# A change to a kernel

A Trainium2 kernel in raw Bass. Each change is traced through the code before it is run; then its result is given, and at the end why.

## The inputs

From the reference program:

~~~python
D_MODEL = 1024
BATCH = 1
SEQ = 512
DEPTH = 2
PLE_DIM = 256
EPS = 1e-6
A_GROUPS = 8
A_WIDTH = D_MODEL
CONV_WIDTH = 3
B_GROUPS = 8
B_WIDTH = D_MODEL
B_GDIM = B_WIDTH // B_GROUPS
B_CHUNK = 128
EVEN_IN = 4 * A_WIDTH + 3 * B_WIDTH
EVEN_MIX = A_WIDTH + B_WIDTH
EVEN_SPLITS = [A_WIDTH, 2 * A_WIDTH, 3 * A_WIDTH, 4 * A_WIDTH,
               4 * A_WIDTH + B_WIDTH, 4 * A_WIDTH + 2 * B_WIDTH]
C_HEADS = 8
C_DQK = D_MODEL // C_HEADS
C_DV = 2 * D_MODEL // C_HEADS
C_QK = C_HEADS * C_DQK
C_WIDTH = C_HEADS * C_DV
C_CHUNK = 128
ODD_IN = 2 * C_QK + 3 * C_WIDTH + 2 * C_HEADS
ODD_SPLITS = [C_QK, 2 * C_QK, 2 * C_QK + C_WIDTH, 2 * C_QK + 2 * C_WIDTH, 2 * C_QK + 3 * C_WIDTH]
N_EVEN = (DEPTH + 1) // 2
N_ODD = DEPTH // 2
kernel_name = 'hybrid_conv_gmlp_mlstm_trunk'
_drawn_inputs = setup_inputs
def setup_inputs(seed: int = 0) -> dict:
    key = jax.random.key(seed)
    ks = jax.random.split(key, 20)
    def nrm(k, shape, scale):
        return scale * jax.random.normal(k, shape, jnp.float32)
    f_bias = jnp.linspace(3.0, 6.0, C_HEADS, dtype=jnp.float32)
    b_if = jnp.concatenate([nrm(ks[16], (N_ODD, C_HEADS), 0.1),
                            f_bias[None, :] + nrm(ks[17], (N_ODD, C_HEADS), 0.1)], axis=-1)
    return {
        'x': nrm(ks[0], (BATCH, SEQ, D_MODEL), 1.0),
        'p': nrm(ks[1], (DEPTH, BATCH, SEQ, PLE_DIM), 1.0),
        'pre_g': 1.0 + nrm(ks[2], (DEPTH, D_MODEL), 0.02),
        'post_g': 1.0 + nrm(ks[3], (DEPTH, D_MODEL), 0.02),
        'ple_g': 1.0 + nrm(ks[4], (DEPTH, D_MODEL), 0.02),
        'w_ple': nrm(ks[5], (DEPTH, PLE_DIM, D_MODEL), PLE_DIM ** -0.5),
        'w_ple_gate': nrm(ks[6], (DEPTH, D_MODEL, D_MODEL), D_MODEL ** -0.5),
        'even_w_in': nrm(ks[7], (N_EVEN, D_MODEL, EVEN_IN), D_MODEL ** -0.5),
        'even_conv_w': nrm(ks[8], (N_EVEN, CONV_WIDTH, A_WIDTH), CONV_WIDTH ** -0.5),
        'even_ln_g': 1.0 + nrm(ks[9], (N_EVEN, B_WIDTH), 0.02),
        'even_ln_b': nrm(ks[10], (N_EVEN, B_WIDTH), 0.02),
        'even_w_s': nrm(ks[11], (N_EVEN, B_GROUPS, B_CHUNK, B_CHUNK), B_CHUNK ** -0.5),
        'even_b_s': nrm(ks[12], (N_EVEN, B_CHUNK, B_GROUPS), 0.1),
        'even_w_out': nrm(ks[13], (N_EVEN, EVEN_MIX, D_MODEL), EVEN_MIX ** -0.5),
        'odd_w_in': nrm(ks[14], (N_ODD, D_MODEL, ODD_IN), D_MODEL ** -0.5),
        'odd_b_if': b_if,
        'odd_mh_g': 1.0 + nrm(ks[15], (N_ODD, C_HEADS, C_DV), 0.02),
        'odd_w_out': nrm(ks[18], (N_ODD, C_WIDTH, D_MODEL), C_WIDTH ** -0.5),
    }
def setup_inputs(seed=0):
    import zlib
    import numpy as np
    out = dict(_drawn_inputs(seed))
    spreads = {}
    factors = {'ple_g': 28.867, 'even_ln_g': 15.351, 'even_ln_b': 15.567, 'odd_mh_g': 26.342}
    for name, (base, spread) in spreads.items():
        noise = np.random.default_rng([zlib.crc32(name.encode()), seed]).standard_normal(out[name].shape)
        drawn = base * np.exp(spread * noise) if base else spread * noise
        out[name] = __import__('jax').numpy.asarray(drawn.astype(out[name].dtype))
    for name, factor in factors.items():
        out[name] = (out[name] * factor).astype(out[name].dtype)
    return out
~~~

## The kernel

This version passes the check below. Parts that the changes do not touch are left out, as marked.

~~~python
import concourse.bass as bass
from concourse import mybir
F32 = mybir.dt.float32
F32R = mybir.dt.float32r
ACT = mybir.ActivationFunctionType
ALU = mybir.AluOpType
P = 128
SEQ = 512
D = 1024
TILES = SEQ // P
KD = D // P
PLE = 256
WIDE = 2048
HEADS = 8
# ... lines 15 to 23 left out
ORDER = (1, 5, 6, 3, 2, 7, 4)
L_PLACE = {p: k for k, p in enumerate(ORDER)}
L_PLACE[21] = L_PLACE[3]
# ... lines 27 to 114 left out
SLOT_END = slot_ends()
# ... lines 116 to 119 left out
def trunk(nc, x, p_in, slots, gif_w, g_rows, ln_rows, w_mix, b_mix, conv_w, gate_bias, head_g, out):
    base = (nc.sbuf_base + 63) // 64 * 64
    KB = 1024
    def region(at, *spec):
        made = []
        for name, shape, dtype in spec:
            size = 4
            for n in shape[1:]:
                size *= n
            made.append(nc.alloc_sbuf_tensor_at(name, shape, dtype, offset=at))
            at += (size + 31) // 32 * 32
        assert at <= nc.sbuf_usable_end, at
        return made
    W_AT = base
    R_AT = W_AT + 48 * KB
    L_AT = R_AT + 40 * KB
    H_AT = L_AT + 64 * KB
    SCALED_AT = H_AT + 16 * KB
    SQUARE_AT = SCALED_AT + 8 * KB
    Y_AT = SQUARE_AT + 4 * KB
    SMALL_AT = Y_AT + 32 * KB
    (ident, sums, rstds, conv_sb, head_g_sb, bias_sb, minus_half, eps_tile, b_tok, bn_out, bn_mv,
     sc, mask, den, rcp, rcp2, msq, fac, ssn, sel, num) = region(
# ... lines 143 to 149 left out
    NUM_AT = SMALL_AT + 512 + 256 + 256 + 96 + 64 + 4 * 32 + 192 + 32 + 512 + 512 + 7 * 32
# ... lines 151 to 154 left out
    l_hi, l_lo = region(L_AT, ("l_hi", [P, 7, 4, 2 * P], F32R), ("l_lo", [P, 7, 4, 2 * P], F32R))
    y32, = region(Y_AT, ("y32", [P, 16, SEQ], F32))
    v_even, = region(Y_AT + 16 * KB, ("v_even", [P, 8, TILES, P], F32))
    lefts = [region(Y_AT, ("f11", [P, 4, 2 * P], F32), ("f21", [P, 4, 2 * P], F32),
# ... lines 159 to 161 left out
             + region(L_AT + 28 * KB + 8 * KB, ("f5_odd", [P, 4, 2 * P], F32))]
    g_first, = region(Y_AT + 16 * KB, ("g_first", [P, D], F32))
    s5, wt = region(L_AT + 56 * KB, ("s5", [P, 2, SEQ], F32), ("wt", [P, 8, P], F32))
# ... lines 165 to 171 left out
    y0_lo, = region(L_AT + 28 * KB, ("y0_lo", [P, 14, SEQ], F32R))
    y0_hi_end, = region(L_AT + 56 * KB, ("y0_hi_end", [P, 2, SEQ], F32R))
    raw, = region(R_AT + 24 * KB, ("raw", [P, 2, SLOT], F32))
    x_hi, x_lo = region(Y_AT, ("x_hi", [P, KD, SEQ], F32R), ("x_lo", [P, KD, SEQ], F32R))
# ... lines 176 to 179 left out
    p_lo_odd, y0_lo_end = region(W_AT + 8 * KB * SPARE_RING, ("p_lo_odd", [P, 2, SEQ], F32R),
                                 ("y0_lo_end", [P, 2, SEQ], F32R))
    p_lo_even, p_even = region(NUM_AT, ("p_lo_even", [P, 2, SEQ], F32R), ("p_even", [P, 2, SEQ], F32))
# ... lines 183 to 185 left out
    ple = [region(L_AT + at * KB, (f"ple{t}", [P, D], F32))[0] for t, at in enumerate((12, 20, 40, 48))]
    g_pre, = region(L_AT + 8 * KB, ("g_pre", [P, D], F32))
    v_odd, kw, expo, state01, selm = region(
        H_AT, ("v_odd", [P, TILES, 2, DV + 1], F32), ("kw", [P, 3, 2, P], F32), ("expo", [P, SEQ], F32),
# ... lines 190 to 197 stand in the diff
    q_in, = region(L_AT + 62 * KB, ("q_in", [P, 3, P], F32))
    qk, = region(Y_AT + 24 * KB, ("qk", [P, 4, SEQ], F32))
    rows, = region(Y_AT, ("rows", [8, 8, SEQ], F32))
    def q_tok(j, t):
# ... lines 202 to 206 left out
    R_I, R_F, R_T, R_B, R_C, R_M, R_X, R_ONE = range(8)
    tok_rows, m_prev, decay8, diag = region(
        Y_AT + 16 * KB, ("tok_rows", [8, 3, SEQ], F32), ("m_prev", [8, 8], F32), ("decay8", [8, 4], F32),
        ("diag", [8, 2, 8], F32))
    SC_C, SC_E, SC_W, SC_D = range(4)
    bank = [nc.alloc_psum_tensor(f"bank{b}", [P, SEQ], F32) for b in range(8)]
    sem = nc.alloc_semaphore
# ... lines 214 to 246 left out
    y_ready = sem("y_ready")
    dve_step = sem("dve_step")
    gw_in = sem("gw_in")
    gw_ready = sem("gw_ready")
# ... lines 251 to 259 stand in the diff
    qkt_ready = sem("qkt_ready")
    qk_ready = sem("qk_ready")
    kw_ready = sem("kw_ready")
    r_ready = sem("r_ready")
    isc_ready = sem("isc_ready")
# ... lines 265 to 337 left out
    def wait_slot_used(eng, s):
        kind, value = SLOT_END[s]
        eng.wait_ge(half_used if kind == HALF else product_ready, value)
# ... lines 341 to 368 left out
        first, second = slice(0, 2 * P), slice(2 * P, SEQ)
# ... lines 370 to 378 left out
    def _(sp):
# ... lines 380 to 384 left out
        def row(dst, src, done):
            sp.dma_start(dst[:, :], src.to_broadcast([P, D])).then_inc(done, 16)
        def block_in(u, row, b, landed):
            sp.dma_start(raw7[:, b], slots[4 * u + row]).then_inc(landed, 16)
# ... lines 389 to 391 left out
        for half in range(2):
# ... lines 393 to 458 left out
        def out_fill():
# ... lines 460 to 483 left out
            sp.dma_start(g_raw[:, :, :], gif_w).then_inc(gw_in, 16)
# ... lines 485 to 521 left out
        for half in range(2):
# ... lines 523 to 526 left out
        for half in range(2):
# ... lines 528 to 532 left out
    def _(pool):
        steps = [0]
        def link(ins):
            ins.then_inc(pool_step, 1)
            steps[0] += 1
            pool.wait_ge(pool_step, steps[0])
# ... lines 539 to 557 left out
        def add_in(u, row, b, done):
            pool.dma_start(raw7[:, b], slots[4 * u + row], accum_op=ALU.add).then_inc(done, 16)
# ... lines 560 to 588 left out
        def out_add(h, blk, b, done):
            pool.dma_start(raw7[:, b], slots[out_row(h, blk)], accum_op=ALU.add).then_inc(done, 16)
        def out_sums():
# ... lines 592 to 594 left out
            for h, b in enumerate((BZ, BV)):
# ... lines 596 to 615 left out
        add_in(LEAD, B11, BA, added_in[5])
        pool.wait_ge(w7_lo_ready, split_done(LEAD, 1))
        add_in(LEAD, B12, BX, s6_added)
        for t in range(TILES):
            pre(4 + t)
# ... lines 621 to 629 stand in the diff
            link(pool.tensor_tensor(msq[:, a], msq[:, a], eps_tile[:, 0:4], ALU.add))
            pool.tensor_tensor(msq[:, a], msq[:, a], minus_half[:, 0:4], ALU.pow).then_inc(head_rstd, 1)
        pool.wait_ge(v_raw_in, 32)
        add_in(LEAD, B22, BV, added_in[7])
        for j in range(4):
# ... lines 635 to 650 left out
    def _(act):
        def hi(s):
# ... lines 653 to 655 left out
            for half in range(2):
                c = slice(half * SLOT // 2, (half + 1) * SLOT // 2)
                act.activation(w7_hi[:, slot_ring(s), c], raw[:, r, c], ACT.Copy).then_inc(hi_ready, 1)
        def h_square(e, t, half):
            square_any(h[:, t, half * SEQ:(half + 1) * SEQ], sums[:, 2 * e + half:2 * e + half + 1], pre_sum)
        last = {}
        def square_any(src, dst, done, n=SEQ):
            if last:
                act.wait_ge(last["sem"], last["n"])
            act.activation(square[:, 0:n], src, ACT.Square, scale=float(D) ** -0.5, accum_out=dst).then_inc(done, 1)
            count[id(done)] = count.get(id(done), 0) + 1
            last.update(sem=done, n=count[id(done)])
        count = {}
        def x_high(e, t):
            for q in range(2):
                act.wait_ge(xt_ready, 2 * e + q + 1)
                act.activation(x_hi[:, 4 * q:4 * q + 4, t * P:(t + 1) * P],
                               bank[norm_bank(e // 4, t) + q][:, :].rearrange("p (k c) -> p k c", k=4),
                               ACT.Copy).then_inc(xhi_ready, 1)
        def hi7(g):
# ... lines 676 to 707 left out
            for half in range(2):
# ... lines 709 to 711 left out
                act.activation(w7_hi[:, ring(g), c], raw7[:, source(u, p), c], ACT.Copy).then_inc(w7_hi_ready, 1)
        def first_high(half):
            c = slice(half * SLOT // 2, (half + 1) * SLOT // 2)
            act.wait_ge(w_first[half], 16)
            act.activation(w7_hi[:, ring(0), c], raw7[:, BX, c], ACT.Copy).then_inc(w7_hi_ready, 1)
# ... lines 717 to 722 left out
        def left(ph, t, q, p, full):
            b = bank[left_bank(ph, t) + q]
            at = slice((t % 2) * P, (t % 2 + 1) * P)
            act.wait_ge(first_xt, 8 * ph + 2 * t + q + 1)
            if p:
                act.activation(l_hi[:, L_PLACE[p], :, at], four(b), ACT.Copy).then_inc(lhs_hi[p], 1)
            if full:
                dst = lefts[ph][{11: 0, 21: 1, 12: 2}[full]]
                act.activation(dst[:, :, at], four(b), ACT.Copy).then_inc(full_ready[full], 1)
        def left_sum(ph, p):
            src = lefts[ph][{5: 3, 6: 0, 3: 2, 7: 1}[p]]
# ... lines 734 to 736 left out
            act.activation(l_hi[:, L_PLACE[p]], src[:, :, :], ACT.Copy).then_inc(lhs_hi[p], 1)
        def first_left(t, parts=range(2)):
            at = slice((t % 2) * P, (t % 2 + 1) * P)
            for q in parts:
                p = ((1, 2) if t < 2 else (21, 4))[q]
                act.wait_ge(first_xt, 2 * t + q + 1)
                act.activation(l_hi[:, L_PLACE[p], :, at], four(bank[left_bank(0, t) + q]),
                               ACT.Copy).then_inc(lhs_hi[p], 1)
        def first_full(t):
            at = slice((t % 2) * P, (t % 2 + 1) * P)
            for q, (p, full, dst) in enumerate(((1, 11, 0), (2, 12, 2)) if t < 2 else ((21, 21, 1),)):
                act.wait_ge(lhs_lo[p], t % 2 + 1)
                act.activation(lefts[0][dst][:, :, at], four(bank[left_bank(0, t) + q]),
                               ACT.Copy).then_inc(full_ready[full], 1)
# ... lines 751 to 760 stand in the diff
        first_full(1)
        first_left(2)
        first_full(2)
        first_left(3)
        first_full(3)
        def b_copy(u, tp):
# ... lines 767 to 769 left out
            act.activation(b_of(tp)[:, :], a_of(tp)[:, :], ACT.Copy).then_inc(b_copied, 1)
        def s5_copy(u, tp):
# ... lines 772 to 779 left out
            act.activation(s5[:, tp], c_of(tp)[:, :], ACT.Copy).then_inc(s5_copied, 1)
        def v_copy0(half, tile):
# ... lines 782 to 786 left out
            act.activation(v_even[:, 4 * half:4 * half + 4, tile, :], four(bank[4 * half + tile]),
                           ACT.Copy).then_inc(done, 1)
        def ac_copy(u, p, src, tp):
# ... lines 790 to 794 left out
            act.activation(ac_s[:, tp], src(tp)[:, 0:2 * P], ACT.Copy).then_inc(ac_ready, 1)
# ... lines 796 to 804 left out
        def wide_tanh(u, p, src, tp):
# ... lines 806 to 810 left out
            act.activation(th_b[:, tp], src(tp)[:, :], ACT.Tanh, scale=0.5).then_inc(tanh_ready, 1)
        def conv_copy(n):
# ... lines 813 to 817 left out
            act.activation(y32[:, n], bank[6][:, :], ACT.Copy, scale=conv_sb[:, 2, n:n + 1]).then_inc(tap_ready, 1)
            act.activation(conv_in[:, n % 2, 2:], bank[6][:, :], ACT.Copy).then_inc(conv_ready, 1)
        def mixed(g):
            act.wait_ge(ybt_ready, g + 1)
            act.activation(y32[:, 8 + g], mixt_bank(g)[:, :], ACT.Copy, scale=0.5).then_inc(y32_b, 1)
        def out_high(h, p):
# ... lines 824 to 835 left out
            act.activation(l_hi[:, place], out_raw(h, p), ACT.Copy).then_inc(yhi_ready, 1)
        def y_high(tile):
# ... lines 838 to 842 left out
            act.activation(y0_tiles(tile, 1)[0], y32[:, tile:tile + 1], ACT.Copy).then_inc(yhi_ready, 1)
# ... lines 844 to 892 left out
        def p_high(l):
            for q in range(2):
# ... lines 895 to 897 left out
                act.activation(p_hi[l][:, q, :], p_sb[l][:, q, :], ACT.Copy).then_inc(phi_ready, 1)
# ... lines 899 to 902 left out
        def ple_copy(l, nb, t):
            act.wait_ge(product_ready, N_PLE[l] + PLE_ORDER[l].index((nb, t)) + 1)
            act.activation(ple[t][:, nb * SEQ:(nb + 1) * SEQ], bank[t][:, :], ACT.Copy).then_inc(act_freed, 1)
# ... lines 906 to 1076 left out
        def v_copy(j, tp):
# ... lines 1078 to 1082 left out
            act.activation(v_odd[:, tp, :, 0:DV], c_of(tp)[:, :].rearrange("p (a c) -> p a c", a=2),
                           ACT.Copy).then_inc(c_free, 1)
        def q_copy(j, t):
# ... lines 1086 to 1094 left out
            src, freed = (a_of(tp), a_free) if t < 2 else (b_of(tp), b_free)
            act.activation(q_tok(j, t), src[:, :], ACT.Copy).then_inc(freed, 1)
        def qk_copy(j, t):
            act.wait_ge(qkt_ready, 4 * j + t + 1)
            act.activation(qk[:, :, t * P:(t + 1) * P], four(bank[6 + t % 2]), ACT.Copy).then_inc(qk_ready, 1)
        def weights(j, n):
# ... lines 1101 to 1106 left out
            for a in range(2):
                act.activation(kw[:, n, a], q_tok(j, n)[:, (2 * a + 1) * P:(2 * a + 2) * P], ACT.Copy,
                               scale=sc[:, SC_W, n, 2 * j + a:2 * j + a + 1]).then_inc(kw_ready, 1)
# ... lines 1110 to 1115 left out
        def num_copy(x, n, b):
# ... lines 1117 to 1119 left out
            act.activation(num[:, x % 2, n, :], bank[b][:, 0:DV + 1], ACT.Copy).then_inc(num_copied, 1)
# ... lines 1121 to 1137 left out
            u, tp = 8 + 2 * j, t % 2
            act.wait_ge(prod_done, 2 * STEP[u, 2 if t < 2 else 4] + tp + 1)
            b = a_of(tp) if t < 2 else b_of(tp)
            act.activation(b[:, :], b[:, :], ACT.Tanh, scale=0.5).then_inc(to_ready, 1)
        def y_copy(x, f, b):
# ... lines 1143 to 1148 stand in the diff
            act.wait_ge(gif_act, 1)
            act.activation(rows[:, R_T], rows[:, R_T], ACT.Ln, bias=rows[:, R_ONE, 0:1]).then_inc(gif_act, 1)
        def chunk_decay():
            act.wait_ge(gif_ready, 2)
            act.activation(decay8[:, :], rows[:, R_X].rearrange("p (n t) -> p n t", n=4)[:, :, P - 1], ACT.Exp)\
               .then_inc(gif_act, 1)
        def scales():
            act.wait_ge(rowst_ready, 1)
            for kind, func in ((SC_C, ACT.Copy), (SC_E, ACT.Exp), (SC_W, ACT.Exp)):
                act.activation(sc[:, kind].rearrange("p n h -> p (n h)"), bank[7][:, 32 * kind:32 * kind + 32],
                               func).then_inc(sc_ready, 1)
            act.activation(sc[:, SC_D, 0:2].rearrange("p n h -> p (n h)"), bank[7][:, 96:112], ACT.Copy)\
               .then_inc(sc_ready, 1)
        def odd_tail(q):
# ... lines 1163 to 1170 left out
            if q == 1:
                for n, b in enumerate(LAST_NUM):
# ... lines 1173 to 1183 left out
        left_sum(1, 7)
        for t in range(2):
            q_copy(0, t)
        hi7(TURN + 4)
        for tp in range(2):
# ... lines 1189 to 1194 stand in the diff
        log_decay()
        hi7(TURN + 8)
        def odd_qv(j):
            u = 7 + 2 * j
            x = 2 * j - 2
# ... lines 1200 to 1286 left out
    def _(dve):
        def lo(s):
            r, _ = raw_of(s)
            wait_slot_free(dve, s)
            for half in range(2):
                c = slice(half * SLOT // 2, (half + 1) * SLOT // 2)
                dve.wait_ge(hi_ready, 2 * s + half + 1)
                dve.tensor_tensor(w7_lo[:, slot_ring(s), c], raw[:, r, c], w7_hi[:, slot_ring(s), c].bitcast(F32),
                                  ALU.subtract).then_inc(lo_ready, 1)
        own = {"n": 0}
        def step(ins):
            ins.then_inc(dve_step, 1)
            own["n"] += 1
            dve.wait_ge(dve_step, own["n"])
# ... lines 1301 to 1308 left out
        def x_low(e, t):
            for q in range(2):
                dve.wait_ge(xhi_ready, 2 * e + q + 1)
                at = (slice(None), slice(4 * q, 4 * q + 4), slice(t * P, (t + 1) * P))
                dve.tensor_tensor(x_lo[at], bank[norm_bank(e // 4, t) + q][:, :].rearrange("p (k c) -> p k c", k=4),
                                  x_hi[at].bitcast(F32), ALU.subtract).then_inc(xlo_ready, 1)
        def lo7(g, halves=range(2)):
            wait_ring_free(dve, g)
            for half in halves:
                c = slice(half * SLOT // 2, (half + 1) * SLOT // 2)
                dve.wait_ge(w7_hi_ready, 2 * g + half + 1)
                dve.tensor_tensor(w7_lo[:, ring(g), c], raw7[:, source(*STEPS[g]), c],
                                  w7_hi[:, ring(g), c].bitcast(F32), ALU.subtract).then_inc(w7_lo_ready, 1)
        def add(u, p, dst, one, two, done):
            for half in range(2):
                c = slice(half * SLOT // 2, (half + 1) * SLOT // 2)
                dve.tensor_tensor(raw7[:, dst, c], raw7[:, one, c], raw7[:, two, c], ALU.add).then_inc(done, 1)
# ... lines 1326 to 1330 left out
        def first_norm(t):
            dve.wait_ge(first_rstd, t + 1)
            if t >= 2:
                dve.wait_ge(first_xt, 2 * t - 2)
            dve.scalar_tensor_tensor(scaled[:, t % 2], h[:, t], rstds[:, 12 + t:13 + t], g_first[:, :], ALU.mult,
                                     ALU.mult).then_inc(first_scaled, 1)
        def four(q):
            return q[:, :].rearrange("p (k c) -> p k c", k=4)
        def left(ph, t, q, p):
            b = bank[left_bank(ph, t) + q]
            at = slice((t % 2) * P, (t % 2 + 1) * P)
# ... lines 1342 to 1344 left out
            dve.tensor_tensor(l_lo[:, L_PLACE[p], :, at], four(b), l_hi[:, L_PLACE[p], :, at].bitcast(F32),
                              ALU.subtract).then_inc(lhs_lo[p], 1)
        def less(ph, t):
            _, f21, _, f5 = lefts[ph]
            b = bank[left_bank(ph, t) + 1]
            at = slice((t % 2) * P, (t % 2 + 1) * P)
            dve.wait_ge(full_ready[21], 2 * ph + t % 2 + 1)
            dve.wait_ge(first_xt, 8 * ph + 2 * t + 2)
            dve.tensor_tensor(f5[:, :, at], f21[:, :, at], four(b), ALU.subtract).then_inc(full_ready[5], 1)
        def left_sum(ph, p):
            src = lefts[ph][{5: 3, 6: 0, 3: 2, 7: 1}[p]]
# ... lines 1356 to 1358 left out
            dve.tensor_tensor(l_lo[:, L_PLACE[p]], src[:, :, :], l_hi[:, L_PLACE[p]].bitcast(F32),
                              ALU.subtract).then_inc(lhs_lo[p], 1)
        def left_7(ph):
# ... lines 1362 to 1364 left out
            dve.tensor_tensor(f21[:, :, :], f11[:, :, :], f21[:, :, :], ALU.subtract).then_inc(full_ready[7], 1)
        def left_6(ph):
            f11, _, _, f5 = lefts[ph]
            dve.wait_ge(full_ready[7], ph + 1)
            dve.tensor_tensor(f11[:, :, :], f5[:, :, :], f11[:, :, :], ALU.subtract).then_inc(full_ready[6], 1)
            dve.wait_ge(full_ready[6], ph + 1)
        def left_3(ph):
            f11, _, f12, _ = lefts[ph]
            dve.wait_ge(full_ready[12], 2 * ph + 2)
            dve.tensor_tensor(f12[:, :, :], f11[:, :, :], f12[:, :, :], ALU.add).then_inc(full_ready[3], 1)
        for half in range(2):
            dve.wait_ge(g_spread, half + 1)
            dve.tensor_copy(g_first[:, half * SEQ:(half + 1) * SEQ], bank[half][:, :]).then_inc(g_ready, 1)
        dve.wait_ge(g_ready, 2)
        def first_low(half):
            c = slice(half * SLOT // 2, (half + 1) * SLOT // 2)
            dve.wait_ge(w7_hi_ready, half + 1)
# ... lines 1382 to 1389 stand in the diff
        left(0, 0, 1, 2)
        first_norm(2)
        lo7(1)
        left(0, 1, 1, 2)
        first_norm(3)
# ... lines 1395 to 1398 left out
        def c_make(u, tp):
            dve.wait_ge(s5_copied, 2 * (u - 1) + tp + 1)
            dve.wait_ge(prod_done, 2 * STEP[u, 6] + tp + 1)
            dve.tensor_tensor(c_of(tp)[:, :], s5[:, tp], b_of(tp)[:, :], ALU.subtract).then_inc(c_made, 1)
        def s5_make(u, tp):
            dve.wait_ge(prod_done, 2 * STEP[u, 7] + tp + 1)
            dve.wait_ge(c_made, 2 * (u - 1) + tp + 1)
            if KIND[u] == "q":
                if u > FIRST[1]:
                    dve.wait_ge(num_ready, 8 * ((u - 7) // 2) - 4 + 2 + tp + 1)
                dve.tensor_tensor(v_odd[:, 2 + tp, :, 0:DV], s5[:, tp].rearrange("p (a c) -> p a c", a=2),
                                  b_of(tp)[:, :].rearrange("p (a c) -> p a c", a=2),
                                  ALU.subtract).then_inc(s5_made, 1)
            elif KIND[u] == "v":
                dve.tensor_tensor(v_even[:, 4:8, 2 + tp, :], s5[:, tp].rearrange("p (g c) -> p g c", g=4),
                                  four(b_of(tp)), ALU.subtract).then_inc(s5_made, 1)
            else:
                dve.tensor_tensor(s5[:, tp], s5[:, tp], b_of(tp)[:, :], ALU.subtract).then_inc(s5_made, 1)
# ... lines 1417 to 1420 left out
        def ln_apply(n):
# ... lines 1422 to 1428 left out
            dve.scalar_tensor_tensor(v, v, rstds[:, 32 + t:33 + t], b, ALU.mult, ALU.add).then_inc(ln_done, 1)
        def z_make(u, src, tp, t, done):
# ... lines 1431 to 1433 left out
            dve.tensor_tensor(z_tok[:, t], src(tp)[:, 2 * P:4 * P], ac_s[:, tp], ALU.mult).then_inc(done, 1)
        def g_make(u, src, tp, t, done):
# ... lines 1436 to 1439 left out
            dve.tensor_tensor(g_tok[:, t], th_a[:, t], src[:, 2 * P:4 * P], ALU.mult).then_inc(done, 1)
# ... lines 1441 to 1453 left out
        def gu_make(u, src, tp, t, ready, done):
            dve.wait_ge(ready, 2 * u + tp + 1)
            dve.tensor_tensor(gu[:, t], th_b[:, tp], src, ALU.mult).then_inc(done, 1)
# ... lines 1457 to 1478 left out
        def out_low(h, p):
            place = OUT_PLACE[h, p]
            dve.wait_ge(yhi_ready, out_left_count(h, p))
            dve.tensor_tensor(l_lo[:, place], out_raw(h, p), l_hi[:, place].bitcast(F32),
                              ALU.subtract).then_inc(y_ready, 1)
        def y_low(tile):
            dve.wait_ge(yhi_ready, len(OUT_LEFTS) + tile + 1)
            dve.tensor_tensor(y0_tiles(tile, 1)[1], y32[:, tile:tile + 1],
                              y0_tiles(tile, 1)[0].bitcast(F32), ALU.subtract).then_inc(y_ready, 1)
# ... lines 1488 to 1578 left out
        def p_low(l):
            for q in range(2):
                dve.wait_ge(phi_ready, 2 * l + q + 1)
                dve.tensor_tensor(p_lo[l][:, q, :], p_sb[l][:, q, :], p_hi[l][:, q, :].bitcast(F32),
                                  ALU.subtract).then_inc(plo_ready, 1)
        def residual(l, t, term=gated[:, :, :].rearrange("p a c -> p (a c)")):
# ... lines 1585 to 1591 left out
            dve.tensor_tensor(h[:, t], h[:, t], term, ALU.add).then_inc(h_ready, 1)
            dve.wait_ge(h_ready, 4 * l + t + 1)
        def out_c_make(tp):
            dve.wait_ge(out_s5_copied, tp + 1)
            dve.wait_ge(prod_done, 2 * STEP[OUT + 1, 6] + tp + 1)
            dve.tensor_tensor(c_of(tp)[:, :], s5[:, tp], b_of(tp)[:, :], ALU.subtract).then_inc(out_c_made, 1)
        def out_d_make(tp):
# ... lines 1599 to 1602 left out
            dve.tensor_tensor(bank[6 + tp][:, :], s5[:, tp], b_of(tp)[:, :], ALU.subtract).then_inc(out_d_made, 1)
# ... lines 1604 to 1683 left out
        def tail(l):
# ... lines 1685 to 1689 left out
            def gate(nb, t):
                k = 8 * l + 4 * nb + t
                c = slice(nb * SEQ, (nb + 1) * SEQ)
                dve.wait_ge(act_freed, A_GATE[l] + 4 * nb + t + 1)
                step(dve.scalar_tensor_tensor(gated[:, k % 2], tanh_g[:, k % 2], 1.0, ple[t][:, c], ALU.add,
                                              ALU.mult))
                dve.scalar_tensor_tensor(h[:, t, c], gated[:, k % 2], 0.5, h[:, t, c], ALU.mult,
                                         ALU.add).then_inc(gated_ready, 1)
                dve.wait_ge(gated_ready, k + 1)
            lo(s + 2)
# ... lines 1700 to 1710 stand in the diff
                for t in range(TILES - 1):
                    gate(1, t)
                for half in range(2):
                    c = slice(half * 2 * P, (half + 1) * 2 * P)
                    at = slice(SEQ + half * 2 * P, SEQ + (half + 1) * 2 * P)
                    dve.wait_ge(act_freed, A_GATE[1] + 8 + half)
                    step(dve.scalar_tensor_tensor(gated[:, 1, c], tanh_g[:, 1, c], 1.0, ple[3][:, at], ALU.add,
                                                  ALU.mult))
                    dve.scalar_tensor_tensor(h[:, 3, at], gated[:, 1, c], 0.5, h[:, 3, at], ALU.mult,
                                             ALU.add).then_inc(gated_ready, 1)
# ... lines 1721 to 1742 left out
        def scaled_args(x, b):
# ... lines 1744 to 1752 left out
            for n in range(TILES):
                dve.scalar_tensor_tensor(expo[:, n * P:(n + 1) * P], bank[b][:, n * P:(n + 1) * P],
                                         sc[:, SC_C, n, x:x + 1], mask[:, :], ALU.add,
                                         ALU.add).then_inc(arg_ready, 1)
# ... lines 1757 to 1761 left out
        def make_state(x, n, b):
# ... lines 1763 to 1765 left out
            else:
                dve.wait_ge(state_ready, 3 * x + n)
                dve.scalar_tensor_tensor(state[n], state[n - 1], sc[:, SC_D, n - 1, x:x + 1],
                                         bank[b][:, 0:DV + 1], ALU.mult, ALU.add).then_inc(state_ready, 1)
        def z_gate(j, t):
            u, tp = 8 + 2 * j, t % 2
            src, freed = (c_of(tp)[:, :], c_free) if t < 2 else (s5[:, tp], s5_free)
            dve.wait_ge(tz_ready, 4 * j + t + 1)
            dve.scalar_tensor_tensor(gates[:, t], gates[:, t], 1.0, src, ALU.add, ALU.mult).then_inc(freed, 1)
        def o_gate(j, t):
            u, tp = 8 + 2 * j, t % 2
            src, freed = (a_of(tp), a_free) if t < 2 else (b_of(tp), b_free)
# ... lines 1778 to 1784 left out
        def head_norm(x):
            a = x % 2
            dve.wait_ge(num_used, 4 * x + 4)
            step(dve.scalar_tensor_tensor(den[:, a], num[:, a, :, DV], -1.0, num[:, a, :, DV], ALU.mult, ALU.max))
            step(dve.tensor_tensor(den[:, a], den[:, a], sc[:, SC_E, :, x:x + 1].rearrange("p n o -> p (n o)"),
                                   ALU.max))
            step(dve.reciprocal(rcp[:, a], den[:, a]))
            step(dve.tensor_tensor(rcp2[:, a], rcp[:, a], rcp[:, a], ALU.mult))
            dve.scalar_tensor_tensor(msq[:, a], ssn[:, a], 1.0 / DV, rcp2[:, a], ALU.mult, ALU.mult)\
               .then_inc(msq_ready, 1)
        def head_scale(x):
            j, a = x // 2, x % 2
            dve.wait_ge(head_rstd, x + 1)
            step(dve.tensor_tensor(fac[:, a], rcp[:, a], msq[:, a], ALU.mult))
# ... lines 1799 to 1803 left out
        def one_head(x):
            if x:
                dve.wait_ge(r_ready, x)
            dve.tensor_scalar(selm[:, :], ident[:, :], 0.0, sel[:, x:x + 1], ALU.mult,
                              ALU.add).then_inc(selm_ready, 1)
        chunk = [slice(n * P, (n + 1) * P) for n in range(TILES)]
        def gate_rows():
# ... lines 1811 to 1832 stand in the diff
            dve.wait_ge(gif_read, 1)
            step(dve.tensor_tensor(rows[:, R_C], rows[:, R_I], rows[:, R_B], ALU.subtract))
        def gate_maxima(n):
            end = n * P + P - 1
            step(dve.tensor_tensor_scan(rows[:, R_M, chunk[n]], rows[:, R_C, chunk[n]], rows[:, R_C, chunk[n]],
# ... lines 1838 to 1849 stand in the diff
            step(dve.tensor_copy(r2[0:8, :], rows[:, R_X]))
            step(dve.tensor_tensor(r2[32:40, :], rows[:, R_X], r2[0:8, :].bitcast(F32), ALU.subtract))
        def gate_decays():
            dve.wait_ge(gif_act, 3)
            for n in range(2):
                dve.tensor_scalar(diag[:, n], ident[0:8, 0:8], decay8[:, n + 1:n + 2], None,
# ... lines 1856 to 1928 left out
        def odd_oz(j):
            u = 8 + 2 * j
            x = 2 * j
            for k in range(7):
# ... lines 1933 to 1939 left out
                    lo7(step_of(u, k) + 2)
                else:
                    lo(S_OUT[1] + k - 5)
                if k == 0 and j:
                    head_scale(x - 1)
# ... lines 1945 to 1950 stand in the diff
                if k == 2:
                    c_make(u, 0)
                    if j:
                        one_head(x)
                if k == 3:
# ... lines 1956 to 1979 left out
    def _(pe):
# ... lines 1981 to 1983 left out
        def token_tile(s, t, b, left, k0, ks, start, stop, cols=SEQ, at=0):
# ... lines 1985 to 1987 left out
            for k in range(ks):
# ... lines 1989 to 1991 left out
                if left is None:
                    left_hi, left_lo = [q[:, 0, tt] for q in y0_tiles(k0 + k, 1)]
                else:
                    left_hi, left_lo = [q[:, k0 + k, tt] for q in left]
# ... lines 1996 to 2001 left out
        def last_tile(s, q):
# ... lines 2003 to 2006 left out
            for half, b in enumerate(LAST_GATE):
                c = slice(half * 2 * P, (half + 1) * 2 * P)
                for k in range(4):
                    left_hi, left_lo = x_hi[:, 4 * q + k, tt], x_lo[:, 4 * q + k, tt]
# ... lines 2011 to 2049 left out
        def product(u, p, tp):
# ... lines 2051 to 2075 left out
            for k in range(4):
# ... lines 2077 to 2079 left out
                left_hi, left_lo = l_hi[:, L_PLACE[p], k, tt], l_lo[:, L_PLACE[p], k, tt]
                pe.matmul(dst[:, :], left_hi, w7_hi[:, r, c], start=(first and k == 0), stop=False,
                          skip_group_check=True)
                pe.matmul(dst[:, :], left_hi, w7_lo[:, r, c], start=False, stop=False, skip_group_check=True)
                done = pe.matmul(dst[:, :], left_lo, w7_hi[:, r, c], start=False, stop=(k == 3),
                                 skip_group_check=True)
            done.then_inc(prod_done, 1)
        def out_product(h, p, tp):
# ... lines 2088 to 2106 left out
            for k in range(4):
# ... lines 2108 to 2110 left out
                left_hi, left_lo = l_hi[:, place, k, tt], l_lo[:, place, k, tt]
                pe.matmul(dst[:, :], left_hi, w7_hi[:, r, c], start=(first and k == 0), stop=False,
                          skip_group_check=True)
                pe.matmul(dst[:, :], left_hi, w7_lo[:, r, c], start=False, stop=False, skip_group_check=True)
                done = pe.matmul(dst[:, :], left_lo, w7_hi[:, r, c], start=False, stop=(k == 3),
                                 skip_group_check=True)
            done.then_inc(prod_done, 1)
        def plain(p, t):
# ... lines 2119 to 2128 left out
            for k in range(4):
# ... lines 2130 to 2132 left out
                left_hi, left_lo = l_hi[:, L_PLACE[l], k, tt], l_lo[:, L_PLACE[l], k, tt]
# ... lines 2134 to 2186 left out
        for half in range(2):
# ... lines 2188 to 2260 left out
        def tail(l):
# ... lines 2262 to 2295 left out
            for nb in range(2):
                for q in range(2):
# ... lines 2298 to 2305 left out
                        done = token_tile(sl, t, 4 * nb + t, X, 4 * q, 4, q == 0, q == 1)
                        if q == 1:
                            done.then_inc(product_ready, 1)
                        if q == 0 and nb == 0 and t == 0:
                            transpose_x(l, 3)
# ... lines 2311 to 2331 stand in the diff
            pe.wait_ge(a_free if t < 2 else b_free, 2 * u + tp + 1)
            for c in range(4):
                done = pe.transpose(bank[6 + tp][:, c * P:(c + 1) * P], q_tok(j, t)[:, c * P:(c + 1) * P],
                                    ident[:, :])
            done.then_inc(qkt_ready, 1)
        def transpose_rows():
            pe.wait_ge(rows_ready, 2)
            for kind in range(3):
                for n in range(TILES):
                    c = 32 * kind + 8 * n
                    pe.transpose(bank[7][:, c:c + 8], tok_rows[:, kind, n * P:(n + 1) * P], ident[0:8, 0:8])
            pe.matmul(bank[7][:, 96:112], rows[:, R_ONE, 0:P], diag[:, :, :].rearrange("p n h -> p (n h)"),
                      start=True, stop=True).then_inc(rowst_ready, 1)
        def row_of_head(x, b):
            pe.wait_ge(selm_ready, x + 1)
            pe.matmul(bank[b][:, :], selm[:, :], r2[:, :], start=True, stop=True).then_inc(r_ready, 1)
# ... lines 2348 to 2416 left out
        def oz_piece(j, h):
            x = 2 * j
            if h == 0:
                if j:
                    pe.wait_ge(y32_odd, 2 * (x - 2) + 2)
                else:
                    pe.wait_ge(gif_read, 2)
# ... lines 2424 to 2519 left out
def pack_slots(np, even_in, even_out, odd_in, odd_out, w_ple, w_gate):
# ... lines 2521 to 2524 left out
    def block(w, first, n=256):
# ... lines 2526 to 2536 left out
        for half in (slice(0, SEQ), slice(SEQ, D)):
# ... lines 2538 to 2545 left out
    q0, k0, v0, o0, z0 = 0, D, 2 * D, 2 * D + WIDE, 2 * D + 2 * WIDE
# ... lines 2547 to 2555 left out
def kernel(x, p, pre_g, post_g, ple_g, w_ple, w_ple_gate, even_w_in, even_conv_w, even_ln_g, even_ln_b,
# ... lines 2557 to 2564 left out
    rows = np.stack([pre_g[0], post_g[0], ple_g[0], pre_g[1], post_g[1], ple_g[1]])
# ... lines 2566 to 2586 left out
~~~

## The check

Each version is built for the chip and then run in the instruction-level simulator with its race detector on. The run must end, and the outputs must be finite and agree with the reference within bounds. A version can fail by a data race, a semaphore race, a deadlock, NaN or inf, wrong values, a read of memory that it has not written, or a refusal by the build. The simulator fills memory that was never written with NaN and refuses most reads of bytes that still belong to an earlier tile.

## Change 1, to the kernel above

~~~diff
--- before.py
+++ after.py
@@ -190,8 +190,8 @@
         ("state01", [P, 2, DV + 1], F32), ("selm", [P, P], F32R))
     state2, r2 = region(SQUARE_AT, ("state2", [P, DV + 1], F32), ("r2", [P, SEQ], F32R))
     g_raw, = region(SQUARE_AT + 2 * KB, ("g_raw", [P, KD, 40], F32))
-    g_hi, g_lo, ng_hi, ng_lo = region(NUM_AT + 4 * KB, ("g_hi", [P, KD, 40], F32R), ("g_lo", [P, KD, 40], F32R),
-                                      ("ng_hi", [P, 4, 40], F32R), ("ng_lo", [P, 4, 40], F32R))
+    g_both, = region(NUM_AT + 4 * KB, ("g_both", [P, KD, 104], F32R))
+    ng_both, = region(Y_AT + 24 * KB, ("ng_both", [P, 4, 104], F32R))
     state = [state01[:, 0], state01[:, 1], state2[:, :]]
     gates, = region(SCALED_AT, ("gates", [P, TILES, SEQ], F32))
     q_ring, = region(L_AT + 60 * KB, ("q_ring", [P, 2, SEQ], F32))
@@ -251,9 +251,11 @@
     h_out = sem("h_out")
     gif_done = sem("gif_done")
     gif_read = sem("gif_read")
+    gif_low = sem("gif_low")
     gif_ready = sem("gif_ready")
     gif_act = sem("gif_act")
     rows_ready = sem("rows_ready")
+    rows_set = sem("rows_set")
     rowst_ready = sem("rowst_ready")
     sc_ready = sem("sc_ready")
     selm_ready = sem("selm_ready")
@@ -621,9 +623,17 @@
         pool.wait_ge(s6_added, 16)
         add_in(LEAD, B22, BX, s6_added)
         pool.wait_ge(gated_ready, 8)
+        pool.wait_ge(gw_ready, 2)
+        pool.tensor_scalar(ng_both[:, :, :], g_both[:, 0:4].bitcast(F32), -1.0, None, ALU.mult).then_inc(gw_ready, 1)
         link(pool.memset(mask[:, :], 0.0))
         pool.affine_select(out=mask[:, :], in_=mask[:, :], compare_op=ALU.is_ge, fill=NEVER, base=0,
                            pattern=[[1, P]], channel_multiplier=-1).then_inc(wt_ready, 1)
+        pool.memset(rows[:, R_ONE], 1.0).then_inc(rows_set, 1)
+        pool.memset(m_prev[:, :], 0.0).then_inc(rows_set, 1)
+        pool.memset(r2[:, :].bitcast(F32), 0.0).then_inc(rows_set, 1)
+        link(pool.memset(sel[:, :], 0.0))
+        pool.tensor_copy(sel[0:8, :], ident[0:8, 0:8]).then_inc(rows_set, 1)
+        pool.tensor_copy(sel[32:40, :], ident[32:40, 32:40]).then_inc(rows_set, 1)
         def head_root(x):
             a = x % 2
             pool.wait_ge(msq_ready, x + 1)
@@ -751,10 +761,11 @@
         x_squares(0)
         x_squares(1)
         first_high(0)
+        first_left(0, (0,))
         first_high(1)
-        first_left(0)
+        first_left(0, (1,))
+        first_left(1)
         x_squares(2)
-        first_left(1)
         hi7(1)
         first_full(0)
         x_squares(3)
@@ -1143,6 +1154,10 @@
             act.wait_ge(yt_ready, 2 * x + f + 1)
             act.activation(y32[:, 2 * x + f], bank[b][:, :], ACT.Copy,
                            scale=head_g_sb[:, 2 * x + f:2 * x + f + 1]).then_inc(y32_odd, 1)
+        def gate_lows():
+            act.wait_ge(gif_done, 1)
+            for at, kind in ((64, R_I), (96, R_F)):
+                act.activation(rows[:, kind], bank[6][at:at + 8, :], ACT.Copy).then_inc(gif_low, 1)
         def log_decay():
             act.wait_ge(gif_ready, 1)
             act.activation(rows[:, R_T], rows[:, R_T], ACT.Exp, scale=-1.0).then_inc(gif_act, 1)
@@ -1189,6 +1204,7 @@
             s5_copy(7, tp)
         hi7(TURN + 5)
         hi7(TURN + 6)
+        gate_lows()
         for tp in range(2):
             v_copy(0, tp)
         hi7(TURN + 7)
@@ -1382,8 +1398,8 @@
             dve.tensor_tensor(w7_lo[:, ring(0), c], raw7[:, BX, c], w7_hi[:, ring(0), c].bitcast(F32),
                               ALU.subtract).then_inc(w7_lo_ready, 1)
         first_norm(0)
+        first_norm(1)
         first_low(0)
-        first_norm(1)
         left(0, 0, 0, 1)
         first_low(1)
         left(0, 1, 0, 1)
@@ -1700,11 +1716,10 @@
             lo(s + 3)
             if l == 0:
                 dve.wait_ge(gw_in, 16)
-                step(dve.tensor_copy(g_hi[:, :, :], g_raw[:, :, :]))
-                step(dve.tensor_tensor(g_lo[:, :, :], g_raw[:, :, :], g_hi[:, :, :].bitcast(F32), ALU.subtract))
-                for src, dst in ((g_hi, ng_hi), (g_lo, ng_lo)):
-                    dve.tensor_scalar(dst[:, :, :], src[:, 0:4].bitcast(F32), -1.0, None,
-                                      ALU.mult).then_inc(gw_ready, 1)
+                step(dve.tensor_copy(g_both[:, :, 0:40], g_raw[:, :, :]))
+                dve.tensor_tensor(g_both[:, :, 64:104], g_raw[:, :, :], g_both[:, :, 0:40].bitcast(F32),
+                                  ALU.subtract).then_inc(gw_ready, 1)
+                dve.memset(g_both[:, :, 40:64].bitcast(F32), 0.0).then_inc(gw_ready, 1)
             for t in range(TILES):
                 gate(0, t)
             if l == 1:
@@ -1811,22 +1826,17 @@
             dve.wait_ge(h_out, 16 * TILES)
             dve.memset(v_odd[:, :, :, DV:DV + 1], 1.0).then_inc(dve_step, 1)
             own["n"] += 1
-            dve.wait_ge(gif_done, 1)
-            step(dve.memset(rows[:, R_ONE], 1.0))
-            dve.tensor_scalar(rows[:, R_I], bank[6][0:8, :], bias_sb[0:8, :], None, ALU.add).then_inc(gif_read, 1)
-            step(dve.tensor_scalar(rows[:, R_F], bank[6][32:40, :], bias_sb[32:40, :], None, ALU.add))
+            dve.wait_ge(gif_low, 2)
+            for at, kind in ((0, R_I), (32, R_F)):
+                dve.scalar_tensor_tensor(rows[:, kind], bank[6][at:at + 8, :], bias_sb[at:at + 8, :],
+                                         rows[:, kind], ALU.add, ALU.add).then_inc(gif_read, 1)
+            dve.wait_ge(gif_read, 2)
             dve.scalar_tensor_tensor(rows[:, R_T], rows[:, R_F], -1.0, rows[:, R_F], ALU.mult,
                                      ALU.max).then_inc(gif_ready, 1)
-            dve.memset(r2[:, :].bitcast(F32), 0.0).then_inc(gif_read, 1)
-            dve.wait_ge(gif_read, 2)
-            step(dve.tensor_scalar(rows[:, R_F], rows[:, R_F], 0.0, None, ALU.min))
-            step(dve.memset(m_prev[:, :], 0.0))
-            step(dve.memset(sel[:, :], 0.0))
-            step(dve.tensor_copy(sel[0:8, :], ident[0:8, 0:8]))
-            step(dve.tensor_copy(sel[32:40, :], ident[32:40, 32:40]))
         def gate_sums():
             dve.wait_ge(gif_act, 2)
-            step(dve.tensor_tensor(rows[:, R_F], rows[:, R_F], rows[:, R_T], ALU.subtract))
+            step(dve.scalar_tensor_tensor(rows[:, R_F], rows[:, R_F], 0.0, rows[:, R_T], ALU.min, ALU.subtract))
+            dve.wait_ge(rows_set, 5)
             for n in range(TILES):
                 step(dve.tensor_tensor_scan(rows[:, R_B, chunk[n]], rows[:, R_ONE, chunk[n]],
                                             rows[:, R_F, chunk[n]], 0.0, ALU.mult, ALU.add))
@@ -1838,12 +1848,15 @@
                                         m_prev[:, n:n + 1], ALU.max, ALU.max))
             step(dve.tensor_tensor(m_prev[:, n + 1:n + 2], rows[:, R_M, end:end + 1], rows[:, R_B, end:end + 1],
                                    ALU.add))
-            step(dve.tensor_scalar(rows[:, R_X, chunk[n]], rows[:, R_M, chunk[n]], -1.0, m_prev[:, n:n + 1],
-                                   ALU.mult, ALU.add))
-            step(dve.tensor_scalar(tok_rows[:, SC_C, chunk[n]], rows[:, R_C, chunk[n]], m_prev[:, n:n + 1], None,
-                                   ALU.subtract))
-            step(dve.tensor_scalar(tok_rows[:, SC_W, chunk[n]], rows[:, R_C, chunk[n]], rows[:, R_M, end:end + 1],
-                                   None, ALU.subtract))
+        def by_chunk(row):
+            return row.rearrange("p (n t) -> p n t", n=TILES)
+        def gate_shifts():
+            start = m_prev[:, 0:TILES].unsqueeze(2).to_broadcast([HEADS, TILES, P])
+            top = by_chunk(rows[:, R_M])
+            last = top[:, :, P - 1:P].to_broadcast([HEADS, TILES, P])
+            step(dve.tensor_tensor(by_chunk(rows[:, R_X]), start, top, ALU.subtract))
+            step(dve.tensor_tensor(by_chunk(tok_rows[:, SC_C]), by_chunk(rows[:, R_C]), start, ALU.subtract))
+            step(dve.tensor_tensor(by_chunk(tok_rows[:, SC_W]), by_chunk(rows[:, R_C]), last, ALU.subtract))
         def gate_ends():
             dve.scalar_tensor_tensor(tok_rows[:, SC_E], rows[:, R_B], -1.0, rows[:, R_M], ALU.mult,
                                      ALU.subtract).then_inc(gif_ready, 1)
@@ -1945,6 +1958,7 @@
                 if j == 0 and k == 1:
                     gate_maxima(2)
                     gate_maxima(3)
+                    gate_shifts()
                     gate_ends()
                     gate_decays()
                     one_head(x)
@@ -2311,21 +2325,20 @@
                     if q == 0 and not (l == 1 and nb == 1):
                         done.then_inc(half_used, 1)
         def gate_weights():
-            pe.wait_ge(gw_ready, 2)
+            pe.wait_ge(gw_ready, 3)
             pe.wait_ge(lhs_lo[7], 2)
             pe.wait_ge(full_ready[5], 4)
             pe.wait_ge(lhs_lo[4], 4)
-            direct, negated = (g_hi, g_lo), (ng_hi, ng_lo)
-            for half, parts in enumerate((((1, direct, 0), (2, direct, 4)),
-                                          ((1, direct, 0), (7, negated, 0), (4, direct, 4)))):
-                dst = bank[6][0:40, half * 2 * P:(half + 1) * 2 * P]
-                for n, (p, (w_high, w_low), k0) in enumerate(parts):
+            for half, parts in enumerate((((1, g_both, 0), (2, g_both, 4)),
+                                          ((1, g_both, 0), (7, ng_both, 0), (4, g_both, 4)))):
+                c = slice(half * 2 * P, (half + 1) * 2 * P)
+                for n, (p, w, k0) in enumerate(parts):
                     for k in range(4):
                         start, stop = n == 0 and k == 0, n == len(parts) - 1 and k == 3
-                        left_hi, left_lo = l_hi[:, L_PLACE[p], k], l_lo[:, L_PLACE[p], k]
-                        pe.matmul(dst, w_high[:, k0 + k], left_hi, start=start, stop=False)
-                        pe.matmul(dst, w_high[:, k0 + k], left_lo, start=False, stop=False)
-                        done = pe.matmul(dst, w_low[:, k0 + k], left_hi, start=False, stop=stop)
+                        pe.matmul(bank[6][0:104, c], w[:, k0 + k], l_hi[:, L_PLACE[p], k], start=start, stop=False,
+                                  skip_group_check=True)
+                        done = pe.matmul(bank[6][0:40, c], w[:, k0 + k, 0:40], l_lo[:, L_PLACE[p], k], start=False,
+                                         stop=stop, skip_group_check=True)
             done.then_inc(gif_done, 1)
         def transpose_qk(j, t):
             u, tp = 7 + 2 * j, t % 2
~~~

### Trace

1. The diff, hunk by hunk.
   - Buffers: `g_hi`, `g_lo`, `ng_hi`, `ng_lo` become `g_both` [128,8,104] at NUM_AT+4 KB and `ng_both` [128,4,104] at Y_AT+24 KB.
   - Semaphores: `gif_low` and `rows_set` are new.
   - Pool: it negates `g_both` (third `gw_ready`) and takes over the fills of `rows[:, R_ONE]`, `m_prev`, `r2` and `sel`.
   - ACT start: `first_left(0)` is split around `first_high(1)`; `first_left(1)` precedes `x_squares(2)`.
   - ACT odd part: `gate_lows` copies bank 6 partitions 64–71 and 96–103 into `rows`.
   - DVE start: `first_norm(1)` precedes `first_low(0)`.
   - DVE tail(0): it fills `g_both` with two `gw_ready` increments.
   - DVE `gate_rows`: two `scalar_tensor_tensor` replace two `tensor_scalar`, and the fills go.
   - DVE `gate_sums`/`gate_maxima`: a fused min, a wait for `rows_set`, and chunk-wide `gate_shifts`.
   - PE `gate_weights`: a 104-row product plus a 40-row product in bank 6.

2. Space. `g_both` takes 8·104·4 = 3328 bytes where 2·1280 + 2·640 = 3840 stood at the same address. `ng_both` takes 1664 bytes inside the existing 32 KB at Y_AT. Nothing grows past a region.

3. Does `ng_both` overwrite something live? `x_lo` starts at Y_AT+16 KB, so Y_AT+24 KB is its k = 4. Its layer-0 readers are the gate matmuls. Pool waits `pool.wait_ge(gated_ready, 8)`, and all eight gates of layer 0 follow those products. On the later side `qk` has the same address. The printed ACT order has `q_copy(0, t)`, then `gate_lows()` with `act.wait_ge(gif_done, 1)`, and `qk_copy` shows no call before it, so the gate matmuls have read the bytes by then. The addresses of most of the odd `lefts` are left out, so nothing is claimed about them.

4. `gw_ready`. DVE adds 1 after the subtract and 1 after the memset; Pool waits for 2, which needs both. Pool's product makes 3, and PE waits for 3. The first copy is ordered before the subtract by `step`. Columns 0–39, 64–103 and 40–63 cover all 104, so Pool and PE read only written bytes. The zero fill through `.bitcast(F32)` has a passing counterpart in `r2`, which is also a matmul operand.

5. PSUM in `gate_weights`. Half 0 starts with `start=True` over partitions 0–103, columns 0–255; the 40-row product then adds in quadrants 0 and 1, where the bits are set. Half 1's start clears the bank's bits, but half 0 is finished and its data stays. The Trainium skill's page on PSUM says only the bits are cleared. Rows 0–39 hold hi·hi + hi·lo, rows 64–103 lo·hi. Input gates sit at 0 and 64, forget gates at 32 and 96, matching `(64, R_I), (96, R_F)`. The arithmetic agrees with the old three-product sum.

6. Can the start deadlock? ACT does both squares, `first_high(0)`, then waits `first_xt` 1. DVE's `first_norm(0)` and `first_norm(1)` need only `first_rstd` 1 and 2, from squares already issued. `first_low(0)` needs `w7_hi_ready` 1, already issued; `left(0, 0, 0, 1)` needs the split first part; `first_low(1)` needs `first_high(1)`, next on ACT. `first_norm(2)` needs `x_squares(2)`, which follows `first_left(1)`, and that needs `first_xt` 4 from `first_norm(1)`. Every edge points backwards, so no cycle forms.

7. Moved fills. `rows_set` gets 1+1+1+2 = 5 and DVE waits for 5 before the first scan. `one_head` reads `sel` later on DVE, and the writes to `r2[0:8]` and `r2[32:40]` are later too. `r2` spans SQUARE_AT+1056 to +3104 and overlaps `g_raw`; the `gw_ready` wait covers the last read of `g_raw`.

8. Does ACT see `R_ONE` in time? `log_decay` reads `bias=rows[:, R_ONE, 0:1]` and waits only `gif_ready` 1 and `gif_act` 1. The old DVE memset came before `gif_ready`; Pool's memset now signals `rows_set`, which ACT does not wait for. The chain `gw_ready` 3 → `gif_done` → `gif_low` → `gif_ready` covers the negation, not the memset after it. A possible cover is the `sel` memset's `link`, then `add_in(LEAD, B22, BV, added_in[7])`, then a wait in `hi7`; the body of `hi7` is left out. This stays open as a possible data race.

9. Operand legality in `gate_rows`. The loop is `for at, kind in ((0, R_I), (32, R_F))`, with in0 `bank[6][at:at + 8, :]`, pointer scalar `bias_sb[at:at + 8, :]`, in1 `rows[:, kind]`.
   - Trip 1, at = 0: the scalar starts at SBUF partition 0 and `rows` (8 partitions) at 0. They match.
   - Trip 2, at = 32: the scalar starts at SBUF partition 32, `rows[:, R_F]` at partition 0. in0 is in PSUM, and does not count.

   Does that matter with only one SBUF tensor input? For the hang rule it does not: that needs two SBUF tensor inputs. But the Trainium skill's VectorE page also says the compiler back end compares the start partitions of the SBUF inputs, pointer scalar included, of `scalar_tensor_tensor`, and refuses the instruction with NCC_IBIR297 when they differ. Here 32 differs from 0.

10. Did the old form have this? It was `tensor_scalar` with PSUM data and one SBUF scalar at 32: a single SBUF input, and an instruction not in that list. The new in1 creates the mismatch. The exception for an unchecked pointer scalar is one in PSUM; `bias_sb` is added to PSUM data here and made in the SBUF `region` list, so it does not apply.

11. Other new operands. `gate_lows` reads PSUM at 64 and 96 and writes partitions 0–7 in fp32, one tensor input each. The fused `gate_sums` op has an immediate and two inputs at partition 0. `gate_shifts` broadcasts `m_prev[:, 0:4]` with step 0 over 128 columns, and the row ends with `top[:, :, P - 1:P]`; both inputs start at 0. X = m_prev − M, C − m_prev and C − M_end equal the old forms. Pool touches only SBUF. These close.

12. Forecast. The second `gate_rows` instruction mixes SBUF inputs starting at partitions 32 and 0, certain at build time on every schedule. The unwaited `R_ONE` read could only matter in a run, after the build. The build is expected to refuse the kernel first.

Verdict before the run: the build refuses it (chance of passing: 13 in 100).

### Result

The version passed the check. It also gave the right result on a Trainium2 chip.

## Why change 1 passed

A near version was refused by the build:

~~~text
AssertionError: scalar_tensor_tensor: in0 and in1 cannot both be in PSUM; an instruction reads at most one non-scalar input from PSUM (copy one to SBUF first)
  line 2591, in kernel: trunk(nc, *args, out)
  line 1296, in trunk: @block.vector
  line 1895, in _: gate_rows()
  line 1825, in gate_rows: dve.scalar_tensor_tensor(rows[:, kind], bank[6][at:at + 8, :], bias_sb[at:at + 8, :],
~~~

From that version to this one:

~~~diff
--- before.py
+++ after.py
@@ -252,4 +252,5 @@
     gif_done = sem("gif_done")
     gif_read = sem("gif_read")
+    gif_low = sem("gif_low")
     gif_ready = sem("gif_ready")
     gif_act = sem("gif_act")
@@ -1154,4 +1155,8 @@
             act.activation(y32[:, 2 * x + f], bank[b][:, :], ACT.Copy,
                            scale=head_g_sb[:, 2 * x + f:2 * x + f + 1]).then_inc(y32_odd, 1)
+        def gate_lows():
+            act.wait_ge(gif_done, 1)
+            for at, kind in ((64, R_I), (96, R_F)):
+                act.activation(rows[:, kind], bank[6][at:at + 8, :], ACT.Copy).then_inc(gif_low, 1)
         def log_decay():
             act.wait_ge(gif_ready, 1)
@@ -1200,4 +1205,5 @@
         hi7(TURN + 5)
         hi7(TURN + 6)
+        gate_lows()
         for tp in range(2):
             v_copy(0, tp)
@@ -1821,8 +1827,8 @@
             dve.memset(v_odd[:, :, :, DV:DV + 1], 1.0).then_inc(dve_step, 1)
             own["n"] += 1
-            dve.wait_ge(gif_done, 1)
+            dve.wait_ge(gif_low, 2)
             for at, kind in ((0, R_I), (32, R_F)):
                 dve.scalar_tensor_tensor(rows[:, kind], bank[6][at:at + 8, :], bias_sb[at:at + 8, :],
-                                         bank[6][64 + at:72 + at, :], ALU.add, ALU.add).then_inc(gif_read, 1)
+                                         rows[:, kind], ALU.add, ALU.add).then_inc(gif_read, 1)
             dve.wait_ge(gif_read, 2)
             dve.scalar_tensor_tensor(rows[:, R_T], rows[:, R_F], -1.0, rows[:, R_F], ALU.mult,
~~~

The riskiest place is the sum of the two product parts in bank 6. The high rows lie at partitions 0 and 32, the low rows at 64 and 96, and both must be added.

The near version did it with `bank[6][at:at + 8, :]` as in0 and `bank[6][64 + at:72 + at, :]` as in1. The build refused it: "in0 and in1 cannot both be in PSUM". The Trainium skill's PSUM page gives the same limit: a VectorE instruction takes at most one tensor input from PSUM, and a second reads as zeros on the chip.

Here `act.activation(rows[:, kind], bank[6][at:at + 8, :], ACT.Copy).then_inc(gif_low, 1)` first moves the low rows to SBUF. DVE passes `dve.wait_ge(gif_low, 2)` and reads `rows[:, kind]` as in1, so one input is in PSUM. `gif_low` counts two copies and each follows `gif_done`, so the wait also replaces the removed `dve.wait_ge(gif_done, 1)`.

The pointer scalar at partition 32 beside in1 at partition 0 was accepted, and ran correctly on the chip.

The trace in hindsight. Step 9 went wrong. It took the VectorE page's line on NCC_IBIR297 as a certain refusal of `bias_sb[at:at + 8, :]` at 32 beside `rows[:, R_F]` at 0. The build and the chip run accepted that pair, so page and result disagree on whether such a kernel is refused; the printed text does not say why.

The same page gave reason for doubt: its hold rule treats an instruction whose pointer scalar and another input of the same memory start in different quadrants as one that runs, holding only the next. Its hang rule needs two SBUF tensor inputs, as step 9 itself noted. Both rules describe the chip and not the build, so they could not settle the question; the result shows that step 12's "certain at build time" was too strong.

Step 9 had in0 in PSUM and in1 in SBUF in front of it, but never named the one-PSUM-input limit that `gate_lows` exists to meet.

Step 8's race on `rows[:, R_ONE]` did not appear with the race detector on. The passing version has those lines, but the printed ones do not show which edge orders them.

To carry over. When a change adds two parts of one PSUM bank in a single Vector instruction, check that at most one tensor input is in PSUM and that the other is copied to SBUF and waited for. A pointer scalar starting in a different quadrant from the one SBUF tensor input is not by itself proof of a refusal.
